# A change to a kernel

A Trainium2 kernel in Tile. Each change is traced through the code before it is run; then its result is given, and at the end why.

## The inputs

From the reference program:

~~~python
D_MODEL = 1024
BATCH = 1
SEQ = 512
DEPTH = 2
CHUNK = 64
N_MIXERS = 2
N_HEADS = 16
HEAD_DIM = D_MODEL // N_HEADS
IDX_HEADS = 8
IDX_DIM = 64
TOPK_MAX = 256
Q_BLOCK = 128
ROPE_THETA = 10000.0
SSM_GROUP = 16
N_GROUPS = D_MODEL // SSM_GROUP
SSM_STATE = 64
D_FF = 2816
CONV_W = 3
EPS = 1e-6
NEG = -1e30
N_ATTN = (DEPTH + 1) // 2
N_SSM = DEPTH // 2
IN_COLS = 3 * D_MODEL + IDX_HEADS * IDX_DIM + IDX_DIM + IDX_HEADS
kernel_name = "chunk_causal_dsa_s5_hybrid"
_drawn_inputs = setup_inputs
def setup_inputs(seed: int = 0) -> dict:
    key = jax.random.key(seed)
    ks = jax.random.split(key, 32)
    D = D_MODEL
    f32 = jnp.float32
    nrm = lambda k, shape, s: jax.random.normal(k, shape, f32) * s
    x = nrm(ks[0], (BATCH, SEQ, D), 1.0)
    c = nrm(ks[1], (BATCH, D), 1.0)
    offsets = jax.random.randint(ks[2], (BATCH, 1), 0, 4096, dtype=jnp.int32)
    positions = (offsets + jnp.arange(SEQ, dtype=jnp.int32)[None, :]).astype(jnp.int32)
    n_idx = jnp.arange(SSM_STATE, dtype=f32)
    return {
        "x": x,
        "c": c,
        "positions": positions,
        "ada_w": nrm(ks[3], (DEPTH, D, 6 * D), 0.5 * D ** -0.5),
        "ada_b": nrm(ks[4], (DEPTH, 6 * D), 0.02),
        "norm_mix": 1.0 + nrm(ks[5], (DEPTH, D), 0.02),
        "norm_ffn": 1.0 + nrm(ks[6], (DEPTH, D), 0.02),
        "attn_w_in": nrm(ks[7], (N_ATTN, D, IN_COLS), D ** -0.5),
        "attn_q_gain": 1.0 + nrm(ks[8], (N_ATTN, HEAD_DIM), 0.02),
        "attn_k_gain": 1.0 + nrm(ks[9], (N_ATTN, HEAD_DIM), 0.02),
        "attn_w_out": nrm(ks[10], (N_ATTN, D, D), D ** -0.5),
        "ssm_a_re": -0.5 * jnp.exp(nrm(ks[11], (N_SSM, N_GROUPS, SSM_STATE), 0.05)),
        "ssm_a_im": math.pi * n_idx + nrm(ks[12], (N_SSM, N_GROUPS, SSM_STATE), 0.05),
        "ssm_log_dt": jax.random.uniform(ks[13], (N_SSM, N_GROUPS), f32, math.log(1e-3), math.log(1e-1)),
        "ssm_b_re": nrm(ks[14], (N_SSM, N_GROUPS, SSM_STATE, SSM_GROUP), (2 * SSM_GROUP) ** -0.5),
        "ssm_b_im": nrm(ks[15], (N_SSM, N_GROUPS, SSM_STATE, SSM_GROUP), (2 * SSM_GROUP) ** -0.5),
        "ssm_c_re": nrm(ks[16], (N_SSM, N_GROUPS, SSM_GROUP, SSM_STATE), SSM_STATE ** -0.5),
        "ssm_c_im": nrm(ks[17], (N_SSM, N_GROUPS, SSM_GROUP, SSM_STATE), SSM_STATE ** -0.5),
        "ssm_d": nrm(ks[18], (N_SSM, D), 1.0),
        "ssm_w_glu": nrm(ks[19], (N_SSM, D, 2 * D), D ** -0.5),
        "ffn_w_up": nrm(ks[20], (DEPTH, D, 2 * D_FF), D ** -0.5),
        "ffn_conv_w": nrm(ks[21], (DEPTH, CONV_W, 2 * D_FF), CONV_W ** -0.5),
        "ffn_conv_b": nrm(ks[22], (DEPTH, 2 * D_FF), 0.02),
        "ffn_w_down": nrm(ks[23], (DEPTH, D_FF, D), D_FF ** -0.5),
    }
def setup_inputs(seed=0):
    import zlib
    import numpy as np
    out = dict(_drawn_inputs(seed))
    spreads = {}
    factors = {'norm_mix': 8.0,
     'norm_ffn': 6.197,
     'attn_q_gain': 8.0,
     'attn_k_gain': 8.0,
     'ssm_a_re': 64.0,
     'ssm_a_im': 36.752,
     'ssm_log_dt': 42.792,
     'ssm_b_re': 51.272,
     'ssm_b_im': 48.576,
     'ssm_c_re': 52.368,
     'ssm_c_im': 49.304,
     'ffn_conv_b': 6.877}
    for name, (base, spread) in spreads.items():
        noise = np.random.default_rng([zlib.crc32(name.encode()), seed]).standard_normal(out[name].shape)
        drawn = base * np.exp(spread * noise) if base else spread * noise
        out[name] = __import__('jax').numpy.asarray(drawn.astype(out[name].dtype))
    for name, factor in factors.items():
        out[name] = (out[name] * factor).astype(out[name].dtype)
    return out
~~~

## The kernel

This version passes the check below. Parts that the changes do not touch are left out, as marked.

~~~python
import math
from contextlib import ExitStack
import numpy as np
import concourse.bass as bass
import concourse.tile as tile
from concourse import mybir
from concourse._compat import with_exitstack
F32 = mybir.dt.float32
F32R = mybir.dt.float32r
BF = mybir.dt.bfloat16
I32 = mybir.dt.int32
AF = mybir.ActivationFunctionType
# ... lines 13 to 15 left out
P = 128
L = 512
D = 1024
NB = 4
KT = 8
# ... lines 21 to 24 left out
EPS = 1e-6
# ... lines 26 to 29 left out
PI1 = 6.28125
PI2 = float(np.float32(int((TWO_PI - PI1) * 2 ** 17) / 2 ** 17))
PI3 = float(np.float32(TWO_PI - PI1 - PI2))
# ... lines 33 to 39 stand in the diff
    def __init__(self, e, m, fn, a, k, dma):
        self.e, self.m, self.fn, self.a, self.k, self.dma = e, m, fn, a, k, dma
        ap = [v for v in (*a, *k.values()) if isinstance(v, bass.AP)]
# ... lines 43 to 56 left out
def size(ap):
    n = 1
    for s in ap.shape[1:]:
        n *= s
    return n
def in_psum(ap):
    return ap.space == PSUM
def run_bytes(ap):
    n = 4
    for step, cnt in reversed(list(ap.ap)[1:]):
        if step * 4 != n:
# ... lines 68 to 86 stand in the diff
        return 0.44, 0.0
    psum = any(in_psum(v) for v in (out, *ins))
    if op.e == "V":
# ... lines 90 to 123 left out
    return op.e == "V" or op.m != "tensor_scalar"
class Alt:
    def __init__(self, *ops):
        self.ops = ops
class Task:
    __slots__ = ("gen", "prio", "ops", "cond", "n", "ready", "name", "alts")
class Sched:
    def __init__(self):
        self.now = 0.0
        self.free = {e: 0.0 for e in ("PE", "V", "S", "G", "SP")}
# ... lines 134 to 142 left out
    def spawn(self, gen, prio):
        t = Task()
        self.n += 1
        t.gen, t.prio, t.ops, t.cond, t.n, t.ready, t.name, t.alts = gen, prio, None, None, self.n, 0.0, gen.__name__, ()
        self.tasks.append(t)
        self.advance(t)
# ... lines 149 to 229 left out
    def issue(self, t):
        for op in t.ops:
            f = op.e
            for ap in op.ins:
# ... lines 234 to 240 stand in the diff
                    busy, lat, self.fam = busy + 1.3, lat + 1.3, fam
            if op.dma:
                run = min(run_bytes(v) for v in (*op.outs, *op.ins))
                nbytes = 4 * size(op.outs[0]) * op.outs[0].shape[0]
# ... lines 245 to 256 left out
        t.ops = None
        self.advance(t)
    def behind(self, e, prio=5):
        return max(self.free[e], self.now) + sum(took(o)[0] for t in self.tasks if t.ops and t.ops[0].e == e
                                                 and t.ready < self.now + 1.5 and self.prio(t) < prio for o in t.ops)
    def prio(self, t):
        return t.prio() if callable(t.prio) else t.prio
    def run(self):
        while self.tasks:
# ... lines 266 to 278 left out
            for t in self.tasks:
                if t.ops:
                    for op in t.alts[1:]:
                        e, p = t.ops[0].e, (self.prio(t), t.n)
                        behind = max(self.free[e], t.ready, self.held(t.ops[0]))
# ... lines 284 to 304 left out
class Res:
    def __init__(self, sched, pool, tag, n, cols):
        self.s, self.pool, self.tag, self.n, self.cols = sched, pool, tag, n, cols
        self.slots = [0.0] * n
        self.used = 0
    def free(self):
        return self.n - self.used
    def get(self, name, shape=None, dtype=F32):
        assert self.slots, (self.tag, name)
        self.used += 1
        self.slots.sort()
        at = self.slots.pop(0)
        ap = self.pool.tile(shape or [P, self.cols], dtype, tag=self.tag, bufs=self.n, name=name)
        self.s.rec[ap.tensor.name] = {(0, P, 0, 1 << 40, ()): [at, 0.0, ""]}
        return ap
    def put(self, *tiles):
        for ap in tiles:
            self.used -= 1
            assert self.used >= 0
            self.slots.append(self.s.last(ap.tensor.name))
@with_exitstack
def tile_kernel(ctx: ExitStack, tc, t, out):
    nc = tc.nc
    Z = Sched()
    V, S, G, PE, SP = (Engine(k, e) for k, e in (
        ("V", nc.vector), ("S", nc.scalar), ("G", nc.gpsimd), ("PE", nc.tensor), ("SP", nc.sync)))
    families = {AF.Silu: "silu", AF.Exp: "exp", AF.Gelu_apprx_tanh: "gelu", AF.Sigmoid: "sigmoid"}
    Z.fam = "silu"
    Z.funcs = lambda op: next((families[v] for v in op.a if isinstance(v, AF) and v in families), None)
    const = ctx.enter_context(tc.tile_pool(name="const", bufs=1))
    qpool = ctx.enter_context(tc.tile_pool(name="quads", bufs=1))
    rpool = ctx.enter_context(tc.tile_pool(name="rows", bufs=1))
    tpool = ctx.enter_context(tc.tile_pool(name="tmps", bufs=1))
    small = ctx.enter_context(tc.tile_pool(name="small", bufs=2))
    psum = ctx.enter_context(tc.tile_pool(name="psum", bufs=8, space=PSUM))
    dram = ctx.enter_context(tc.tile_pool(name="dram", bufs=1, space=bass.MemoryType.DRAM))
    ctx.enter_context(tc.manual_schedule())
    quad = Res(Z, qpool, "quad", QUADS, 1024)
    tmp = Res(Z, tpool, "tmp", TMPS, 512)
    bank = Res(Z, psum, "bank", 8, 512)
    state = {"side": 0, "side_max": 3, "units": 0, "done": 0}
    flags = set()
    spawn = Z.spawn
    def has(*f):
        return lambda: all(i in flags for i in f)
    def need(banks=0, tmps=0, quads=0):
        return lambda: (state["side"] + banks <= state["side_max"] and bank.free() >= banks
                        and tmp.free() >= tmps and quad.free() >= quads)
    def sbank(name):
        state["side"] += 1
        return bank.get(name)
    def sput(*b):
        state["side"] -= len(b)
        bank.put(*b)
# ... lines 359 to 366 stand in the diff
    dm = sm_b[:, 96:112]
    cw = sm_b[:, 112:376].rearrange("p (l m t) -> p l m t", l=2, t=3)
    cb = sm_b[:, 376:464].rearrange("p (l m) -> p l m", l=2)
    cond = const.tile([P, KT], F32)
    cond_r = const.tile([P, KT, 32], F32)
    ones = const.tile([P, 32], F32)
    nhalf = const.tile([P, 32], F32)
    mods = const.tile([P, 2, 6, KT], F32)
    acol = const.tile([P, 4, KT], F32)
# ... lines 376 to 380 left out
    def DM(dst, src):
        return SP.dma_start(dst, src)
    class Stream:
# ... lines 384 to 389 left out
        def loads(self):
            while self.nd < len(self.plan):
                yield lambda: (self.nd < min(self.stop, self.i + self.ahead)
                               and (quad.free() > self.room or (self.nd <= self.i and quad.free())))
                src, n = self.plan[self.nd]
# ... lines 395 to 415 left out
        def get(self):
            i = self.i
            self.i += 1
            if i not in self.ready:
                yield lambda: i in self.ready
            return self.ready.pop(i)
# ... lines 422 to 426 left out
    for ch in range(2):
# ... lines 428 to 441 left out
    for ch in range(4):
        plan += [(t["w_glu"][ch, kk], 1024) for kk in range(4)]
    ffn1 = len(plan)
    plan += ffn_plan(1)
    WS = Stream(plan)
    def ada_src(layer, grp, k, v):
        o = (2 * grp + v) * D
# ... lines 449 to 454 stand in the diff
        yield DS(brow, t["ada_rows"][layer, grp])
        return brow
    def ada_end(layer, grp, acc, brow):
        yield need(tmps=1)
        rows = tmp.get("rows")
        yield V.tensor_add(rows, acc, brow)
        tmp.put(brow)
        sput(acc)
        yield need(banks=1)
        tr = sbank("adat")
        yield [PE.transpose(tr[:, j * P:(j + 1) * P], rows[:, j * P:(j + 1) * P], ident) for j in range(4)]
        for v in range(2):
            dst = mods[:, layer, 2 * grp + v, :].rearrange("p (c j) -> p c j", c=2)
            src = tr.rearrange("p (j c r) -> p c j r", j=4, c=4)[:, 2 * v:2 * v + 2, :, 0]
            yield V.tensor_copy(dst, src)
        sput(tr)
        for v in range(2):
            vec = 2 * grp + v
            if vec in (1, 4):
# ... lines 474 to 479 stand in the diff
            yield DM(gate_d[layer, grp - 1], rows[64 * o:64 * o + 64:32, :])
        tmp.put(rows)
        if grp:
            yield need(quads=3)
            g = quad.get("gate")
            yield DM(g, gate_d[layer, grp - 1:grp].rearrange("o h n -> o (h n)").to_broadcast([P, D]))
            gates[layer, vec] = g
        flags.add(("ada", layer, grp))
    def ada_first():
# ... lines 489 to 503 left out
        yield need(tmps=1)
# ... lines 505 to 507 left out
        for c in range(4):
# ... lines 509 to 518 left out
            rows = tmp.get("rows")
# ... lines 520 to 535 left out
    def ada_sum(layer, grp, room, on_pe=0):
        yield need(quads=3 + room)
# ... lines 538 to 633 left out
    E0 = {}
    def rstd_of(ss, n, scale, add=EPS):
        v = small.tile([P, n], F32, tag=f"rs_v{n}", bufs=8, name="rs_v")
        yield V.tensor_scalar(v, ss, scale, add, op0=ALU.mult, op1=ALU.add)
        r = small.tile([P, n], F32, tag=f"rs_r{n}", bufs=8, name="rs_r")
        yield G.tensor_tensor(r, v, nhalf[:, :n], op=ALU.pow)
        return r
    def squares(b, lo, hi):
        yield need(tmps=1)
        jk = tmp.get("jk", [P, 1024], BF)
        ss = small.tile([P, 1], F32, tag="ss", bufs=8, name="ss")
        yield S.activation(jk[:, :hi - lo], x[:, b, lo:hi], AF.Square, accum_out=ss)
        tmp.put(jk)
        return ss
    def first_half(b):
        ss = yield from squares(b, 0, 512)
        e = small.tile([P, 1], F32, tag="e0", bufs=8, name="e0")
        yield V.tensor_scalar(e, ss, 1.0 / D, EPS, op0=ALU.mult, op1=ALU.add)
        E0[b] = e
    def norm_rows(b):
        half = b in E0
        ss = yield from squares(b, 512 if half else 0, D)
        r = yield from rstd_of(ss, 1, 1.0 / D, E0.pop(b) if half else EPS)
        yield need(quads=1)
        xn = quad.get("xn")
        yield V.tensor_scalar(xn, x[:, b], r, None, op0=ALU.mult)
        return xn
    def norm_block(b, ni, sh, H, key):
        xn = yield from norm_rows(b)
        for hf in range(2):
            yield need(banks=1, tmps=1)
            pt = sbank("nt")
            ht = tmp.get("ht", [P, 4, P])
            yield [PE.transpose(pt[:, j * P:(j + 1) * P], xn[:, (4 * hf + j) * P:(4 * hf + j + 1) * P], ident)
                   for j in range(4)]
            bs = slice(b * P, (b + 1) * P)
            for j in range(4):
                k = 4 * hf + j
                yield S.activation(ht[:, j], pt[:, j * P:(j + 1) * P], AF.Identity, scale=acol[:, ni, k:k + 1],
                                   bias=sh[:, k:k + 1])
            sput(pt)
            ks = slice(4 * hf, 4 * hf + 4)
            yield V.tensor_copy(H[:, ks, 0, bs], ht)
            yield V.tensor_sub(H[:, ks, 1, bs], ht, H[:, ks, 0, bs])
            tmp.put(ht)
            flags.add((key, hf, b))
        quad.put(xn)
        flags.add((key, b))
    def norm_first(b, xT):
        xn = yield from norm_rows(b)
        for hf in range(2):
# ... lines 685 to 688 left out
            for i in range(2):
                dst = xT[2 * hf + i][:, :, b * P:(b + 1) * P]
                src = pt[:, 256 * i:256 * i + 256].rearrange("p (k n) -> p k n", k=2)
# ... lines 692 to 695 left out
    def mod_first(xT, H):
        for c in range(4):
            yield has(("ada0", c), *[("xT", b) for b in range(NB)])
            for i in range(2):
                k = 2 * c + i
                yield S.activation(xT[c][:, i], xT[c][:, i], AF.Identity, scale=acol[:, 0, k:k + 1],
                                   bias=mods[:, 0, 0, k:k + 1])
# ... lines 703 to 708 left out
    def sincos(pool, ang, shape, tag):
        k = pool.tile(shape, F32, tag=tag + "k", bufs=1, name="sck")
        yield V.tensor_scalar(k, ang, 1.0 / TWO_PI, MAGIC, op0=ALU.mult, op1=ALU.add)
        yield V.tensor_scalar(k, k, MAGIC, None, op0=ALU.subtract)
# ... lines 713 to 715 left out
        yield V.scalar_tensor_tensor(r, k, -PI3, r, op0=ALU.mult, op1=ALU.add)
        yield V.tensor_scalar(r, r, 3.1415925, -3.1415925, op0=ALU.min, op1=ALU.max)
        s = pool.tile(shape, F32, tag=tag + "s", bufs=1, name="scs")
        yield S.activation(s, r, AF.Sin)
        c = pool.tile(shape, F32, tag=tag + "c", bufs=1, name="scc")
        yield S.activation(k, r, AF.Sin, scale=0.5)
# ... lines 722 to 728 stand in the diff
    ap_ = attn_ctx.enter_context(tc.tile_pool(name="attn", bufs=1))
    rC = ap_.tile([P, NB, 3, 64], F32)
    rS = ap_.tile([P, NB, 3, 64], F32)
    mask_all = ap_.tile([P, 10 * P], BF)
    maskb = [mask_all[:, P * b * (b + 1) // 2:P * (b + 1) * (b + 2) // 2] for b in range(NB)]
    wi = ap_.tile([P, NB, 8], F32)
# ... lines 735 to 748 left out
    def tables():
        yield has("smalls")
        pos = ap_.tile([P, NB], F32)
# ... lines 752 to 765 left out
    IX = {}
    def idx_post(ci):
        def post(b, ps):
# ... lines 769 to 787 left out
            js = range(2) if ci else range(3) if b else range(2, 3)
# ... lines 789 to 799 left out
    def idx_gemm(hh, hl):
        yield has(*[("xT", b) for b in range(NB)])
        groups = [(b, ci) for b in range(NB) for ci in range(2) if b or not ci]
        acc = {}
        for kk in range(4):
# ... lines 805 to 808 left out
            for i, (b, ci) in order:
# ... lines 810 to 818 left out
                if k == KT - 1:
                    spawn(idx_post(ci)(b, acc[b, ci]), 2)
            for v in w:
                quad.put(*v)
    def topk():
        yield has(*[("idx", ci, b) for ci in range(2) for b in range(NB) if b or not ci])
        for b in range(1, NB):
# ... lines 826 to 847 stand in the diff
                yield V.max(top, sc[:, :Wd])
                yield V.match_replace(sc[:, :Wd], top, sc[:, :Wd], GONE)
            yield V.tensor_scalar(maskb[b], sc[:, :Wd], -1e38, NEG, op0=ALU.is_gt, op1=ALU.mult)
            yield V.memset(maskb[b][0:64, Wd - 64:Wd], NEG)
            tmp.put(sc)
            flags.add(("mask", b))
# ... lines 854 to 858 left out
    def kq_post(q):
        def post(b, ps):
            v = ps.rearrange("p (h d) -> p h d", d=64)
            yield need(tmps=3)
            ss = small.tile([P, 8], F32, tag="ssq", bufs=8, name="ssq")
# ... lines 864 to 898 left out
    def unit(q, b, j):
        Wd = (b + 1) * P
        bs = slice(b * P, (b + 1) * P)
        kT, qT = KQ[q]
        h0 = 4 * q + 2 * j
# ... lines 904 to 906 left out
        yield need(banks=2, tmps=4)
# ... lines 908 to 923 left out
        for e in range(2):
            yield need(banks=1)
            pt = sbank("pt")
            yield [PE.transpose(pt[:, kb * P:(kb + 1) * P], s[e][:, kb * P:(kb + 1) * P], ident) for kb in range(b + 1)]
            tmp.put(s[e])
            yield Alt(S.copy(pT[e][:, :Wd], pt[:, :Wd]), V.tensor_copy(pT[e][:, :Wd], pt[:, :Wd]))
            sput(pt)
        yield need(banks=1)
        po = sbank("po")
# ... lines 933 to 939 stand in the diff
        yield V.tensor_sub(o[:, 1, bs], po[:, :P], o[:, 0, bs])
        sput(po)
        state["units"] -= 1
        flags.add(("o", h0 // 2, b))
        state["done"] += 1
    def attention():
        left = [(q, b, j) for q in range(4) for b in range(NB) for j in range(2)]
        left.sort(key=lambda u: (u[0] // 2, u[1], u[0]))
# ... lines 948 to 961 left out
    def release_q(q):
        yield has(*[("o", 2 * q + j, b) for j in range(2) for b in range(NB)])
        quad.put(*KQ[q])
        if q % 2:
            yield has(*[("o", 2 * q - 2 + j, b) for j in range(2) for b in range(NB)])
            quad.put(*VT[q // 2])
    def ada0():
        for g in (1, 2):
            yield from ada_sum(0, g, 1, ADA_PE[0])
    def resid(layer, vec, ch, then=None, half=False):
        def post(b, ps):
            gate = gates[layer, vec]
            yield need(tmps=1)
            r = tmp.get("rt")
            yield V.tensor_mul(r, ps, gate[:, ch * 512:(ch + 1) * 512])
            bank.put(ps)
            xs = x[:, b, ch * 512:(ch + 1) * 512]
            E = V if ch else G
            yield E.tensor_add(xs, xs, r)
            tmp.put(r)
            if half:
                yield from first_half(b)
            elif then:
                yield from then(b)
        return post
    def to_ffn(layer, Hs):
        return lambda b: norm_block(b, 2 * layer + 1, mods[:, layer, 3, :], Hs, ("f", layer))
    def ffn(layer, Hs, then, last, hready, mid=None):
        yield has("conv")
        A = {}
        vals = {}
        def up_post(m, ps):
            yield need(tmps=1)
            cv = tmp.get("cv")
            w = cw[:, layer, m]
            yield S.activation(cv, ps, AF.Identity, scale=w[:, 2:3], bias=cb[:, layer, m:m + 1])
# ... lines 998 to 1013 left out
        def up(m, group, parts):
# ... lines 1015 to 1017 left out
            for pt in range(parts):
                for g in range(group):
# ... lines 1020 to 1028 left out
                    for k in range(KT):
                        ws = slice(k * P, (k + 1) * P)
                        h0, h1 = Hs[:, k, 0, pt * n:(pt + 1) * n], Hs[:, k, 1, pt * n:(pt + 1) * n]
# ... lines 1032 to 1058 left out
    C_d = dram.tile([4, 2, P, 8, 128], F32, name="c_d")
    K_d = [dram.tile([P, 16, P], F32, name=f"k_d{q}") for q in range(4)]
    P1_d = dram.tile([4, P, 8, 2, P], F32, name="p1_d")
    T_d = dram.tile([4, 3, P, 512], F32, name="t_d")
# ... lines 1063 to 1074 left out
        def tile(self, shape, dtype, tag=None, bufs=1, name=None):
            n = math.prod(shape[1:])
            tag = tag or name
            if tag not in self.tags:
                self.tags[tag] = self.at
                self.at += 128 if tag.startswith("cm") else n
            o = self.tags[tag]
            v = self.whole[:, o:o + n]
            return v.rearrange("p (a b) -> p a b", a=shape[1]) if len(shape) == 3 else v
# ... lines 1084 to 1157 left out
    def store_tables(qt, T):
        for i in range(3):
            yield DM(T_d[qt, i], T[i].rearrange("p j c -> p (j c)"))
        tmp.put(*T)
        flags.add(("tables", qt))
    def store_ops(qt, jq, p1, C, ks, dB):
        for g2 in range(2):
            r32 = slice(64 * g2, 64 * g2 + 32)
            yield V.tensor_add(ks[r32, jq, 0:16], ks[r32, jq, 0:16], dB[r32, jq])
# ... lines 1167 to 1175 stand in the diff
        if jq.start:
            yield has(("stored", qt, 0))
            for s in range(8):
                for g2 in range(2):
                    yield DM(K_d[qt][16 * s:16 * s + 16, 8 * g2:8 * g2 + 8, 16 * s:],
                             ks[64 * g2:64 * g2 + 16, :, :P - 16 * s])
# ... lines 1182 to 1185 left out
        yield need(quads=2)
        zq = quad.get("zq", [P, 8, P])
        yield G.memset(zq, 0.0)
        for qt in range(4):
# ... lines 1190 to 1192 left out
    def build_tables(bp):
        ep, d8 = BC["ep"], BC["d8"]
        for qt in range(4):
            js = slice(8 * qt, 8 * qt + 8)
            yield need(tmps=5)
            T = [tmp.get(f"T{i}", [P, 8, 64]) for i in range(3)]
# ... lines 1199 to 1207 left out
    def build_ops(bp):
        coef, pw, pr = BC["coef"], BC["pw"], BC["pr"]
        for qt in range(4):
            js = slice(8 * qt, 8 * qt + 8)
# ... lines 1212 to 1235 left out
            for hq in range(2):
# ... lines 1237 to 1268 left out
                kb = sbank("kb")
                ops = []
                for ih in range(2):
                    for i in range(2):
                        for g2 in range(2):
                            rows = slice(64 * g2, 64 * g2 + 64)
                            for ip in range(2):
                                ii = 2 * ih + ip
                                jj = 4 * hq + ii
# ... lines 1278 to 1282 left out
                yield ops
                jq = slice(4 * hq, 4 * hq + 4)
                for g2 in range(2):
                    for ip in range(2):
                        qd = 64 * g2 + 32 * ip
                        yield S.copy(ks[64 * g2:64 * g2 + 32, jq.start + ip:jq.stop:2],
# ... lines 1289 to 1320 stand in the diff
    TT = {}
    rooms = {}
    X8 = []
    U = []
    HG = {}
    SP_ = {}
    def new_x8():
        xu = rpool.tile([P, 2, 4096], F32, tag="R", bufs=1, name="XU")
        X8.append(xu[:, 0].rearrange("p (s f) -> p s f", s=8))
        for i in range(2):
            rooms[3 * (1 - i)] = xu[:, i].rearrange("p (q j n) -> p q j n", q=4, j=8)
# ... lines 1332 to 1393 stand in the diff
                              start=True, stop=True, tile_position=(0, 64 * g2))
                    for jj in range(js.start, js.stop) for i in range(2) for g2 in range(2)]
        def turn(js):
            c = slice(64 * js.start, 64 * js.stop)
            yield V.tensor_mul(tt[0][:, c], St[0][:, c], T[0][:, c])
            yield V.tensor_mul(tt[1][:, c], St[1][:, c], T[1][:, c])
            yield addsub(True, tt[0][:, c], tt[0][:, c], tt[1][:, c])
            yield V.tensor_mul(tt[2][:, c], St[1][:, c], T[0][:, c])
            yield V.tensor_mul(tt[3][:, c], St[0][:, c], T[1][:, c])
            yield addsub(False, tt[2][:, c], tt[2][:, c], tt[3][:, c])
        def turn_back(js):
            c = slice(64 * js.start, 64 * js.stop)
# ... lines 1406 to 1441 stand in the diff
        for h in range(2):
            yield need(banks=1)
            py = sbank("py")
            ops = []
            for jj in range(4):
                j8 = 4 * h + jj
# ... lines 1448 to 1456 stand in the diff
            sput(py)
        flags.add(("y", q))
# ... lines 1459 to 1465 stand in the diff
            yield need(banks=1)
            pg = sbank("pg")
            yield [PE.transpose(pg[:, tt_ * P:(tt_ + 1) * P], gy[:, 4 * th_ + tt_].rearrange("p j c -> p (j c)"), ident)
                   for tt_ in range(4)]
            for g2 in range(2):
                src = pg.rearrange("p (t g c) -> p t g c", t=4, g=2)[:, :, g2]
                dh = Hq[g2][:, 0].rearrange("p (c t) -> p t c", t=8)[:, 4 * th_:4 * th_ + 4]
                dl = Hq[g2][:, 1].rearrange("p (c t) -> p t c", t=8)[:, 4 * th_:4 * th_ + 4]
                yield S.copy(dh, src)
                yield V.tensor_sub(dl, src, dh)
            sput(pg)
        quad.put(gy)
# ... lines 1478 to 1490 stand in the diff
        sg[b] = tmp.get("sg")
        yield S.activation(sg[b], ps, AF.Sigmoid)
        bank.put(ps)
    def a_post(ch, then):
        def post(b, ps):
            yield lambda: b in sg
            s_ = sg.pop(b)
            yield V.tensor_mul(s_, ps, s_)
            bank.put(ps)
            yield G.tensor_mul(s_, s_, gates[1, 2][:, ch * 512:(ch + 1) * 512])
            xs = x[:, b, ch * 512:(ch + 1) * 512]
            yield V.tensor_add(xs, xs, s_)
            tmp.put(s_)
            if ch:
# ... lines 1505 to 1508 left out
    def main():
        yield has("consts")
        H = new_H()
# ... lines 1512 to 1518 left out
        IX["k"] = tmp.get("kiT")
        yield from idx_gemm(hh, hl)
        state["side_max"] = 3
        flags.add(("mask", 0))
        spawn(topk(), 1.5)
# ... lines 1524 to 1530 stand in the diff
                yield lambda: quad.free() >= 4
                KQ[q] = [quad.get("kT", [P, 2, L]), quad.get("qT", [P, 2, L])]
                yield from gemm(KT, 512, hh, hl, kq_post(q))
            else:
                yield lambda: quad.free() >= 4
# ... lines 1536 to 1541 left out
        yield from gemm(KT, 512, oh[0], oh[1], resid(0, 2, 0, None, True), tail=4,
                        bready=lambda b: all(("o", k, b) in flags for k in range(KT)))
# ... lines 1544 to 1547 left out
        yield from gemm(KT, 512, oh[0], oh[1], resid(0, 2, 1, to_ffn(0, HF)), tail=8)
        quad.put(*[OT[k] for k in range(KT)], gates[0, 2])
        yield has("constants")
        attn_ctx.close()
        bctx = ExitStack()
        bp = bctx.enter_context(tc.tile_pool(name="build", bufs=1))
# ... lines 1554 to 1560 stand in the diff
        WS.stop = WS.hold = glu0
        yield from ffn(0, HF, to_ssm, False, lambda n: (("f", 0), n // P - 1) in flags, mid)
        yield has(*[("xd", b) for b in range(NB)])
        yield has(*[(k, q) for k in ("built", "tables") for q in range(4)], ("ada", 1, 0))
        quad.put(gates[0, 5])
# ... lines 1566 to 1579 stand in the diff
        WS.stop = WS.hold = len(plan)
        state["side_max"] = 4
        gh = ((lambda k, b: HG[k // 2][k % 2][:, 0, b * P:(b + 1) * P]),
              (lambda k, b: HG[k // 2][k % 2][:, 1, b * P:(b + 1) * P]))
        H1 = None
        for ch in range(2):
# ... lines 1586 to 1605 left out
    Z.warm = warm
# ... lines 1607 to 1610 left out
def layout(inp):
# ... lines 1612 to 1614 left out
    def fp(a, axis=-1):
        a = np.moveaxis(a, axis, -1)
        s = a.shape
        a = np.swapaxes(a.reshape(s[:-1] + (-1, 32, 16)), -1, -2).reshape(s)
        return np.moveaxis(a, -1, axis)
# ... lines 1620 to 1644 left out
    def gp(a):
        a = a.reshape((32, 2, 64) + a.shape[2:])
        return np.moveaxis(a, 0, 2).reshape((128, 32) + a.shape[3:])
    ldt = np.broadcast_to(f("ssm_log_dt")[0][:, None], (64, 64))
    r["ssm_a"] = np.stack([gp(f("ssm_a_re")[0]), gp(f("ssm_a_im")[0]), gp(ldt)], 1)
    r["ssm_b"] = np.stack([gp(f("ssm_b_re")[0]), gp(f("ssm_b_im")[0])], 1)
    r["ssm_c"] = np.stack([gp(f("ssm_c_re")[0].transpose(0, 2, 1)), gp(f("ssm_c_im")[0].transpose(0, 2, 1))], 1)
# ... lines 1652 to 1660 stand in the diff
    r["ident"] = np.eye(128, dtype=np.float32)
    r["inv_freq"] = (10000.0 ** (-np.arange(32) / 32)).astype(np.float32)[None]
    wide = lambda n: np.broadcast_to(r.pop(n).reshape(1, -1), (128, r_size[n]))
# ... lines 1664 to 1673 stand in the diff
    return {k: c(v) for k, v in r.items()}
def unlayout(o):
    return np.ascontiguousarray(np.swapaxes(o.reshape(o.shape[:-1] + (2, 16, 32)), -1, -2).reshape(o.shape))
# ... lines 1677 to 1689 left out
~~~

## The check

Each version is built for the chip and then run in the instruction-level simulator with its race detector on. The run must end, and the outputs must be finite and agree with the reference within bounds. A version can fail by a data race, a semaphore race, a deadlock, NaN or inf, wrong values, a read of memory that it has not written, or a refusal by the build. The simulator fills memory that was never written with NaN and refuses most reads of bytes that still belong to an earlier tile. Tile gives a tile its slot at its first write; tiles of one tag take their slots in the order in which the code first writes them, while other ready work may be reordered; a deadlock over slots is found when the kernel is built.

## Change 1, to the kernel above

~~~diff
--- before.py
+++ after.py
@@ -33,7 +33,9 @@
 IDX_COLS = (320, 264)
 QUADS = 27
 TMPS = 12
-SMALL_A, SMALL_B = 364, 464
+TMPS2 = 15
+Q_ROOM = (2, 6, 6, 4)
+SMALL_A, SMALL_B = 332, 464
 ADA_PE = (8, 8)
 class Op:
     __slots__ = ("e", "m", "fn", "a", "k", "outs", "ins", "dma", "ready")
@@ -68,19 +70,21 @@
             break
         n *= cnt
     return n
-def took(op):
+def took(op, alone=False):
     out, ins = op.outs[0], op.ins
     n = max(size(v) for v in (out, *ins[:1]))
     if op.e == "PE":
         lhs, rhs = op.a[1], op.a[2]
         if op.m == "transpose":
-            t = 0.109 * size(out) / P if size(out) >= 64 else 0.06
+            t = 0.109
             return t, t + 0.2
         cols, w = size(rhs), size(lhs)
         if rhs.dtype == F32R:
             t = 0.013 + cols * 4.167e-4
         else:
             f = (64 if rhs.shape[0] <= 64 else P) / P * (32 if w <= 32 else 64 if w <= 64 else P) / P
+            if alone and f < 1:
+                f = 1.2
             t = max(0.056, f * cols * 4 * 4.167e-4 + 0.008)
         return t, max(t, cols * 4.167e-4 * (1 if rhs.dtype == F32R else 4)) + 0.2
     if op.dma:
@@ -234,7 +238,7 @@
                 assert ap.space == bass.MemoryType.DRAM or any(
                     v[2] for v in self.rec.get(ap.tensor.name, {}).values()), ("read before it is written", ap.tensor.name)
             start = max(self.free[f], t.ready, self.held(op))
-            busy, lat = took(op)
+            busy, lat = took(op, len(t.ops) == 1)
             if f == "S" and not op.dma and self.funcs is not None:
                 fam = self.funcs(op)
                 if fam is not None and fam != self.fam:
@@ -359,8 +363,8 @@
     x = const.tile([P, NB, D], F32)
     sm_a = const.tile([P, SMALL_A], F32, name="sm_a")
     sm_b = const.tile([P, SMALL_B], F32, name="sm_b")
-    ccol, gains, pos_f, inv, gm = sm_a[:, 0:8], sm_a[:, 8:40], sm_a[:, 40:44], sm_a[:, 44:76], sm_a[:, 76:108]
-    qkg, ident = sm_a[:, 108:236], sm_a[:, 236:364]
+    ccol, gains, pos_f, inv = sm_a[:, 0:8], sm_a[:, 8:40], sm_a[:, 40:44], sm_a[:, 44:76]
+    qkg, ident = sm_a[:, 76:204], sm_a[:, 204:332]
     gains = gains.rearrange("p (v k) -> p v k", v=4)
     qkg = qkg.rearrange("p (i d) -> p i d", i=2)
     prm = sm_b[:, 0:96].rearrange("p (i j) -> p i j", i=3)
@@ -449,6 +453,7 @@
         return t["ada_w"][layer, k * P:(k + 1) * P, o:o + D]
     gates = {}
     gate_d = dram.tile([2, 2, 2, 512], F32, name="gate_d")
+    mod_d = dram.tile([2, 2, 512], F32, name="mod_d")
     def ada_bias(layer, grp):
         yield need(tmps=1)
         brow = tmp.get("brow")
@@ -474,6 +479,8 @@
                 i = 2 * layer + (vec == 4)
                 yield V.scalar_tensor_tensor(acol[:, i, :], mods[:, layer, vec, :], 1.0, gains[:, i, :],
                                              op0=ALU.add, op1=ALU.mult)
+        if layer and not grp:
+            yield DM(mod_d.rearrange("v h n -> (v h) n"), rows[::32, :])
         if grp:
             vec = 3 * grp - 1
             o = vec - 2 * grp
@@ -722,7 +729,6 @@
         yield V.tensor_mul(c, k, k)
         yield V.tensor_scalar(c, c, -2.0, 1.0, op0=ALU.mult, op1=ALU.add)
         return s, c
-    aU = const.tile([P, 2, 64], F32, name="aU")
     keep_ctx = ExitStack()
     keep = keep_ctx.enter_context(tc.tile_pool(name="keep", bufs=1))
     attn_ctx = ExitStack()
@@ -826,22 +832,24 @@
             Wd = (b + 1) * P
             yield need(tmps=2)
             sc = tmp.get("score")
-            for h in range(8):
-                yield need(banks=1, tmps=1)
-                pl = sbank("pl")
-                rl = tmp.get("relu")
-                qt = IX["q"][h // 4]
-                rows = slice(64 * (h % 2), 64 * (h % 2) + 64)
-                yield PE.matmul(pl[:, :Wd], qt[rows, (h % 4) // 2, b * P:(b + 1) * P], IX["k"][rows, :Wd],
-                                start=True, stop=True)
-                yield S.activation(rl[:, :Wd], pl[:, :Wd], AF.Relu, scale=0.125)
-                sput(pl)
-                if h == 0:
-                    yield V.tensor_scalar(sc[:, :Wd], rl[:, :Wd], wi[:, b, h:h + 1], None, op0=ALU.mult)
-                else:
-                    yield V.scalar_tensor_tensor(sc[:, :Wd], rl[:, :Wd], wi[:, b, h:h + 1], sc[:, :Wd],
-                                                 op0=ALU.mult, op1=ALU.add)
-                tmp.put(rl)
+            for h0 in range(0, 8, 2):
+                yield need(banks=2, tmps=2)
+                pl = [sbank("pl") for _ in range(2)]
+                rl = [tmp.get("relu") for _ in range(2)]
+                qt = IX["q"][h0 // 4]
+                rows = [slice(64 * e, 64 * e + 64) for e in range(2)]
+                yield [PE.matmul(pl[e][:, :Wd], qt[rows[e], (h0 % 4) // 2, b * P:(b + 1) * P], IX["k"][rows[e], :Wd],
+                                 start=True, stop=True) for e in range(2)]
+                for e in range(2):
+                    h = h0 + e
+                    yield S.activation(rl[e][:, :Wd], pl[e][:, :Wd], AF.Relu, scale=0.125)
+                    sput(pl[e])
+                    if h == 0:
+                        yield V.tensor_scalar(sc[:, :Wd], rl[e][:, :Wd], wi[:, b, h:h + 1], None, op0=ALU.mult)
+                    else:
+                        yield V.scalar_tensor_tensor(sc[:, :Wd], rl[e][:, :Wd], wi[:, b, h:h + 1], sc[:, :Wd],
+                                                     op0=ALU.mult, op1=ALU.add)
+                    tmp.put(rl[e])
             yield V.memset(sc[0:64, Wd - 64:Wd], NEG)
             for _ in range(16):
                 top = small.tile([P, 8], F32, tag="top", bufs=2, name="top")
@@ -933,7 +941,7 @@
         yield [PE.matmul(po[64 * e:64 * e + 64, :P],
                          VT[q // 2][kb // 2][:, kb % 2, ((h0 + e) % 8) * 64:((h0 + e) % 8 + 1) * 64],
                          pT[e][:, kb * P:(kb + 1) * P], start=(kb == 0), stop=(kb == b), tile_position=(0, 64 * e))
-               for e in range(2) for kb in range(b + 1)]
+               for kb in range(b + 1) for e in range(2)]
         tmp.put(*pT)
         o = OT[h0 // 2]
         yield S.copy(o[:, 0, bs], po[:, :P])
@@ -1167,9 +1175,7 @@
         for h in range(2):
             yield DM(P1_d[qt, :, jq.start + 2 * h:jq.start + 2 * h + 2], p1[h])
         for i in range(2):
-            for g2 in range(2):
-                r64 = slice(64 * g2, 64 * g2 + 64)
-                yield DM(C_d[qt, g2, 64 * i:64 * i + 64, jq], C[i][r64, :, 1:].rearrange("p j k c -> p j (k c)"))
+            yield DM(C_d[qt, i, :, jq], C[i][:, :, 1:].rearrange("p j k c -> p j (k c)"))
         quad.put(*C)
         tmp.put(*p1)
         flags.add(("stored", qt, jq.start))
@@ -1289,32 +1295,32 @@
                                      kb[qd:qd + 32, :2 * P].rearrange("p (a b) -> p a b", a=2))
                 sput(kb)
                 spawn(store_ops(qt, jq, p1, C, ks, dB), 2.5)
-    def ada1():
-        for grp in range(3):
-            yield from ada_sum(1, grp, 5, ADA_PE[1])
-            if grp == 0:
-                yield need(tmps=4)
-                rp, ex = tmp.get("rep", [P, 4, P]), tmp.get("ex", [P, 2, KT, 32])
-                yield DM(rp, t["ssm_rep"])
-                for i, col in enumerate((acol[:, 2, :], mods[:, 1, 0, :])):
-                    yield V.tensor_mul(ex[:, i], col[:, :, None].to_broadcast([P, KT, 32]),
-                                       gm[:, None, :].to_broadcast([P, KT, 32]))
-                yield need(banks=1)
-                pb = sbank("aU")
-                ops = []
-                for i in range(2):
-                    ev = ex[:, i].rearrange("p (h c) g -> p c h g", h=2)
-                    for c in range(4):
-                        ops.append(PE.matmul(pb[:, 64 * i:64 * i + 64], rp[:, c], ev[:, c], start=(c == 0),
-                                             stop=(c == 3)))
-                yield ops
-                tmp.put(rp, ex)
-                yield V.tensor_copy(aU.rearrange("p i g -> p (i g)"), pb[:, :P])
-                sput(pb)
+    def ada1(*groups):
+        for grp in groups:
+            yield from ada_sum(1, grp, 2 if grp else 5, ADA_PE[1])
+    ROWS = {}
+    def mod_rows():
+        yield has(("ada", 1, 0))
+        yield need(quads=5)
+        a, sh = quad.get("arow"), quad.get("shrow")
+        gr = quad.get("grow")
+        yield DM(gr, t["gain_row"])
+        for v, r in ((0, sh), (1, a)):
+            yield DM(r, mod_d[v:v + 1].rearrange("o h n -> o (h n)").to_broadcast([P, D]))
+        yield V.scalar_tensor_tensor(a, a, 1.0, gr, op0=ALU.add, op1=ALU.mult)
+        quad.put(gr)
+        ROWS["a"], ROWS["s"] = a, sh
     def to_ssm(b):
-        xn = yield from norm_rows(b)
+        ss = yield from squares(b, 512, D)
+        r = yield from rstd_of(ss, 1, 1.0 / D, E0.pop(b))
+        yield lambda: "s" in ROWS
+        yield need(quads=1)
+        xn = quad.get("xn")
         for h in range(2):
-            yield DM(X8[0][64 * h + 16 * b:64 * h + 16 * b + 16], xn[:, 512 * h:512 * h + 512])
+            c = slice(512 * h, 512 * h + 512)
+            yield V.scalar_tensor_tensor(xn[:, c], x[:, b, c], r, ROWS["a"][:, c], op0=ALU.mult, op1=ALU.mult)
+            yield Alt(*[E.tensor_add(xn[:, c], xn[:, c], ROWS["s"][:, c]) for E in (V, G)])
+            yield DM(X8[0][64 * h + 16 * b:64 * h + 16 * b + 16], xn[:, c])
         quad.put(xn)
         flags.add(("xd", b))
     OPS = {}
@@ -1332,62 +1338,53 @@
     def load_ops():
         for q in range(4):
             yield has(("built", q))
-            if q:
-                yield (has(("u", 7)) if q == 3 else has(*[("xd", b) for b in range(NB)]))
-            qn = (2, 12, 12, 4)[q]
-            yield need(quads=qn)
+            if q == 2:
+                yield has(*[("xd", b) for b in range(NB)])
+            if q == 3:
+                yield has(*[("u", m) for m in range(8)])
+            yield need(quads=Q_ROOM[q])
             p1 = [quad.get("p1", [P, 4, 2, P]) for _ in range(2)]
+            for i in range(2):
+                yield DM(p1[i], P1_d[q, :, 4 * i:4 * i + 4])
+            if q == 0:
+                yield need(tmps=7)
+            else:
+                yield lambda: SP_ and SP_["tmpS"].free() >= 3
+            res = SP_["tmpS"] if q else tmp
+            T = [res.get(f"T{i}") for i in range(3)]
+            for i in range(3):
+                yield DM(T[i], T_d[q, i])
+            TT[q] = T, res
             if q not in rooms:
+                yield need(quads=4)
                 r = [quad.get("op", [P, 8, P]) for _ in range(4)]
             else:
                 r = [rooms[q][:, i] for i in range(4)]
-            for i in range(2):
-                yield DM(p1[i], P1_d[q, :, 4 * i:4 * i + 4])
             Kt, CA = r[:2], r[2:]
             for i in range(2):
                 yield DM(Kt[i], K_d[q][:, 8 * i:8 * i + 8])
             for i in range(2):
                 yield DM(CA[i], C_d[q, i])
             OPS[q] = p1, CA, Kt, (q not in rooms)
-            if q == 0:
-                yield need(tmps=7)
-                yield from load_table(0, tmp)
-    def load_table(q, res):
-        T = [res.get(f"T{i}") for i in range(3)]
-        for i in range(3):
-            yield DM(T[i], T_d[q, i])
-        TT[q] = T, res
-    def load_tables():
-        for q in range(1, 4):
-            yield lambda: SP_["tmpS"].free() >= 3
-            yield from load_table(q, SP_["tmpS"])
-    def u_oct(o):
+    def u_four(m):
         yield has("x8l")
         yield need(banks=1)
         pu = sbank("pu")
-        rows = slice(64 * (o // 4), 64 * (o // 4) + 64)
-        xg = X8[0][rows].rearrange("c s (k g) -> c (s k) g", g=32)
-        yield [PE.transpose(pu[:, 64 * g:64 * g + 64], xg[:, :, 8 * (o % 4) + g], ident[rows, rows]) for g in range(8)]
-        us = U[o // 2][:, 8 * (o % 2):8 * (o % 2) + 8]
-        if Z.behind("S", 1.5) + 3.4 < Z.behind("V", 1.5) + 0.7:
-            for g in range(8):
-                yield S.activation(us[:, g], pu[:, 64 * g:64 * g + 64], AF.Identity,
-                                   scale=aU[:, 0, 8 * o + g:8 * o + g + 1], bias=aU[:, 1, 8 * o + g:8 * o + g + 1])
-            sput(pu)
-        else:
-            yield V.tensor_mul(us, pu.rearrange("p (g c) -> p g c", g=8),
-                               aU[:, 0, 8 * o:8 * o + 8, None].to_broadcast([P, 8, 64]))
-            sput(pu)
-            yield Alt(*[E.tensor_add(us, us, aU[:, 1, 8 * o:8 * o + 8, None].to_broadcast([P, 8, 64])) for E in (V, G)])
-        flags.add(("u", o))
+        xg = X8[0].rearrange("c s (k g) -> c (s k) g", g=32)
+        yield [PE.transpose(pu[:, P * i:P * i + P], xg[:, :, 4 * m + i], ident) for i in range(4)]
+        src = pu.rearrange("p (g h c) -> p h g c", g=4, h=2)
+        for h in range(2):
+            dst = U[2 * h + m // 4][:, 4 * (m % 4):4 * (m % 4) + 4]
+            yield Alt(S.copy(dst, src[:, h]), V.tensor_copy(dst, src[:, h]))
+        sput(pu)
+        flags.add(("u", m))
     def ssm_quarter(q):
         yield lambda: q in OPS and q in TT and (q == 0 or ("s", q - 1) in flags)
         p1, CA, Kt, own = OPS[q]
         T, tres = TT[q]
-        yield has(("u", 2 * q))
         parts = [slice(0, 8)] if q else [slice(0, 4), slice(4, 8)]
         def addsub(t_add, o, a, b):
-            return Alt(*[(E.tensor_add if t_add else E.tensor_sub)(o, a, b) for E in (V, G)])
+            return Alt(*[(E.tensor_add if t_add else E.tensor_sub)(o, a, b) for E in ((G, V) if q else (V, G))])
         def states(js):
             return [PE.matmul(St[i][64 * g2:64 * g2 + 64, jj * 64:jj * 64 + 64],
                               p1[jj // 4][:, jj % 4, i, 64 * g2:64 * g2 + 64], U[q][:, 2 * jj + g2],
@@ -1406,36 +1403,32 @@
             def sh(a):
                 return a.rearrange("p (j c) -> p j c", j=8)[:, js, :63]
             for i in range(2):
-                yield V.tensor_tensor_scan(z[i][:, c], T[2][:, c], tt[2 * i][:, c], 0.0, op0=ALU.mult, op1=ALU.add)
-            yield V.tensor_mul(uu[0][:, c], z[0][:, c], T[0][:, c])
-            yield V.tensor_mul(u2[0][:, c], z[1][:, c], T[1][:, c])
-            yield V.tensor_mul(uu[1][:, c], z[1][:, c], T[0][:, c])
-            yield V.tensor_mul(u2[1][:, c], z[0][:, c], T[1][:, c])
-            for g2 in range(2):
-                r64 = slice(64 * g2, 64 * g2 + 64)
-                yield addsub(False, X[g2][0:64, js, 1:], sh(uu[0])[r64], sh(u2[0])[r64])
-                yield V.tensor_add(X[g2][64:P, js, 1:], sh(uu[1])[r64], sh(u2[1])[r64])
-        yield need(banks=2, tmps=8)
+                yield V.tensor_tensor_scan(St[i][:, c], T[2][:, c], tt[2 * i][:, c], 0.0, op0=ALU.mult, op1=ALU.add)
+            yield V.tensor_mul(tt[0][:, c], St[0][:, c], T[0][:, c])
+            yield V.tensor_mul(tt[1][:, c], St[1][:, c], T[1][:, c])
+            yield addsub(False, X[0][:, js, 1:], sh(tt[0]), sh(tt[1]))
+            yield V.tensor_mul(tt[2][:, c], St[1][:, c], T[0][:, c])
+            yield V.tensor_mul(tt[3][:, c], St[0][:, c], T[1][:, c])
+            yield addsub(True, X[1][:, js, 1:], sh(tt[2]), sh(tt[3]))
+        res = SP_["tmpS"] if q % 2 else tmp
+        yield need(banks=2)
+        yield lambda: res.free() >= 6
         St = [sbank("sre") for _ in range(2)]
-        tt = [tmp.get(f"t{i}") for i in range(4)]
-        X = [tmp.get(f"X{i}", [P, 8, 64]) for i in range(2)]
-        u2 = [tmp.get(f"v{i}") for i in range(2)]
+        tt = [res.get(f"t{i}") for i in range(4)]
+        X = [res.get(f"X{i}", [P, 8, 64]) for i in range(2)]
+        for i in range(2):
+            yield G.memset(X[i][:, :, 0], 0.0)
         for n, js in enumerate(parts):
-            if n or q:
-                yield has(("u", 2 * q + 1))
+            yield has(*[("u", 4 * (q % 2) + m) for m in range(js.start // 2, js.stop // 2)])
             yield states(js)
             yield from turn(js)
-        sput(*St)
         quad.put(*p1)
         flags.add(("s", q))
-        z = [tt[1], tt[3]]
-        uu = [tt[0], tt[2]]
-        for i in range(2):
-            yield G.memset(X[i][:, :, 0], 0.0)
         for js in parts:
             yield from turn_back(js)
+        sput(*St)
         flags.add(("x", q))
-        tmp.put(*tt, *u2)
+        res.put(*tt)
         tres.put(*T)
         yield lambda: quad.free() >= 1
         gy = quad.get("gy", [P, 8, 8, 16])
@@ -1448,9 +1441,11 @@
                 for g2 in range(2):
                     ops.append(PE.matmul(py[64 * g2:64 * g2 + 64, jj * P:(jj + 1) * P], U[q][:, 2 * j8 + g2],
                                          Kt[g2][:, j8], start=True, stop=False, tile_position=(0, 64 * g2)))
-                for g2 in range(2):
-                    ops.append(PE.matmul(py[64 * g2:64 * g2 + 64, jj * P:(jj + 1) * P], X[g2][:, j8], CA[g2][:, j8],
-                                         start=False, stop=True, tile_position=(0, 64 * g2)))
+                for i in range(2):
+                    for g2 in range(2):
+                        r = slice(64 * g2, 64 * g2 + 64)
+                        ops.append(PE.matmul(py[r, jj * P:(jj + 1) * P], X[i][r, j8], CA[i][r, j8],
+                                             start=False, stop=(i == 1), tile_position=(64 * g2, 64 * g2)))
             yield ops
             yield S.activation(gy[:, :, 4 * h:4 * h + 4].rearrange("p t j c -> p j t c"),
                                py.rearrange("p (j t c) -> p j t c", j=4, t=8), AF.Gelu_apprx_tanh)
@@ -1459,7 +1454,7 @@
         quad.put(U[q])
         if own:
             quad.put(*Kt, *CA)
-        tmp.put(*X)
+        res.put(*X)
         yield lambda: quad.free() >= 2
         Hq = [quad.get("H", [P, 2, L], F32R) for _ in range(2)]
         for th_ in range(2):
@@ -1478,13 +1473,12 @@
         HG[q] = Hq
         flags.add(("g", q))
     def ssm():
-        for o in range(4):
-            spawn(u_oct(o), 1 + 0.01 * o)
+        for m in range(8):
+            spawn(u_four(m), 1 + 0.02 * m)
         for q in range(4):
             spawn(ssm_quarter(q), 1 + 0.1 * q)
-        yield has(("s", 0))
-        for o in range(4, 8):
-            spawn(u_oct(o), 1 + 0.05 * o)
+        return
+        yield
     sg = {}
     def b_post(b, ps):
         yield need(tmps=1)
@@ -1524,7 +1518,7 @@
         for q in range(4):
             spawn(release_q(q), 0)
         spawn(attention(), 0)
-        spawn(ada0(), 2.2)
+        spawn(ada0(), 3.9)
         WS.pool = True
         for kind, q in (("kq", 0), ("kq", 1), ("v", 0), ("kq", 2), ("kq", 3), ("v", 1)):
             if kind == "kq":
@@ -1554,7 +1548,8 @@
         state["side_max"] = 4
         spawn(build_ops(bp), 2.5)
         spawn(build_tables(bp), 2.6)
-        spawn(ada1(), 4)
+        spawn(ada1(0), 4)
+        spawn(mod_rows(), 4)
         def mid():
             new_x8()
             spawn(load_ops(), 3)
@@ -1566,14 +1561,15 @@
         bctx.close()
         keep_ctx.close()
         flags.add("x8l")
+        quad.put(*ROWS.values())
         spc = ExitStack()
         sp = spc.enter_context(tc.tile_pool(name="sp", bufs=1))
         state["side_max"] = 7
-        SP_["tmpS"] = Res(Z, sp, "tmpS", 9, 512)
+        SP_["tmpS"] = Res(Z, sp, "tmpS", TMPS2, 512)
         yield lambda: quad.free() >= 4
         U.extend(quad.get("U", [P, 16, 64]) for _ in range(4))
-        spawn(load_tables(), 2)
         spawn(ssm(), 1)
+        spawn(ada1(1, 2), 9)
         yield has(("s", 1))
         WS.stop = WS.hold = glu0 + 2
         yield has(("g", 0))
@@ -1652,9 +1648,6 @@
     r["ssm_d"] = f("ssm_d").reshape(32, 2, 16).transpose(1, 0, 2)
     p = np.arange(128)
     r["ssm_dmask"] = ((p % 32)[:, None] == np.arange(16)).astype(np.float32)
-    ch = 4 * np.arange(4)[None, :, None] + (p // 32)[:, None, None]
-    r["ssm_rep"] = (ch == (p % 16)[None, None]).astype(np.float32)
-    r["ssm_gmask"] = ((p % 32)[:, None] == np.arange(32)).astype(np.float32)
     wg = fp(f("ssm_w_glu")[0]).reshape(4, 8, 2, 16, 2, 2, 512).transpose(0, 2, 1, 3, 4, 5, 6).reshape(4, 2, 128, 2, 2, 512)
     wg = wg.transpose(4, 3, 0, 2, 1, 5)[:, ::-1]
     r["w_glu"] = wg.reshape(4, 4, 128, 1024)
@@ -1664,10 +1657,10 @@
     r_size = {n: r[n].size for n in ("inv_freq", "qk_gain")}
     flat = lambda n: c(r.pop(n)).reshape(128, -1)
     pos = c(r.pop("positions")).astype(np.int32).view(np.float32)
-    r["small_a"] = np.concatenate([flat("c"), flat("norm_gain"), pos, wide("inv_freq"), flat("ssm_gmask"),
-                                   wide("qk_gain"), flat("ident")], 1)
+    r["small_a"] = np.concatenate([flat("c"), flat("norm_gain"), pos, wide("inv_freq"), wide("qk_gain"), flat("ident")], 1)
     r["small_b"] = np.concatenate([flat("ssm_a"), flat("ssm_dmask"), flat("conv_w"), flat("conv_b")], 1)
     r["ada_w0"] = r["ada_w"][0, :, :2048].reshape(4, 2, 128, 2, 4, 256).transpose(4, 0, 2, 1, 3, 5).reshape(4, 4, 128, 1024)
+    r["gain_row"] = np.broadcast_to(fp(f("norm_mix")[1])[None], (128, 1024))
     b = r.pop("ada_b")
     r["ada_rows"] = np.repeat(b.reshape(2, 3, 4, 512), 32, axis=2)
     r["ada_first"] = np.repeat(b[0, :2048].reshape(2, 4, 2, 128).transpose(0, 2, 1, 3).reshape(4, 4, 128), 32, axis=0)
~~~

### Trace

1. Hunks in order.
 - Constants: `TMPS2 = 15`, `Q_ROOM`, `SMALL_A` 364 to 332.
 - `took`: cost model only.
 - `sm_a` views re-cut, `gm` dropped.
 - New DRAM tile `mod_d`, written in `ada_end`.
 - `aU` dropped.
 - `topk`: heads in pairs, two `pl` banks and two `relu` tmps.
 - `unit`: the loops over `kb` and `e` swapped.
 - `store_ops`: `C_d` indexed by `i` instead of `g2`.
 - `ada1(*groups)`, new `mod_rows`, and `to_ssm` applies scale and shift.
 - `load_ops` absorbs the table loads. `u_four` replaces `u_oct`.
 - `ssm_quarter`: scans into PSUM `St`, X by real/imaginary part, 64-row matmuls, tmps from `tmp` or `tmpS`.
 - `main`: ada priorities, release of ROWS, `tmpS` 9 to 15 slots.
 - `layout`: `ssm_rep` and `ssm_gmask` go, `gain_row` comes.

2. Does `sm_a` match the host array? 8+32+4+32+128+128 = 332. The views end at 8, 40, 44, 76, 204, 332, and the host concatenates c, norm_gain, pos, inv_freq, qk_gain, ident in that order. It matches.

3. `mod_d`: `rows[::32, :]` takes partitions 0, 32, 64, 96. `ada_rows` repeats four rows of 512 by 32, and the copy into `mods` takes column groups `2 * v:2 * v + 2`, so the four rows are (v, h). The destination `(v h) n` agrees. `mod_rows` waits on `("ada", 1, 0)`, added after that DMA is issued, and the DRAM tile carries the write-read dependency. v=0 is shift, v=1 is scale; `a = (a + 1) * gr` repeats the `acol` rule. `gain_row` goes through `fp`, which gives the column order of x (16 rows of 32 inside each 512). Values agree.

4. `topk`: for h0=0, 2, 4, 6, rows 0:64 and 64:128 feed two different banks, so the two row tiles never share a bank. `need(banks=2, tmps=2)` precedes the gets, and no bank is held across that wait. `score` is one held tmp; `relu` tiles return in the same trip. The order of h is unchanged. No fault.

5. `unit`: are two accumulation groups now open in one bank? Yes. e=0 writes partitions 0-63 and e=1 writes 64-127. By the Trainium skill's PSUM page, `first_mm` clears only the bank's written quadrants, and groups in different quadrants are independent. Both have 128 rows, so they are column tiles rather than different row tiles. Closed by `po[64 * e:64 * e + 64, :P]`.

6. `C_d[qt, i, :, jq]` is [128, 4, 128]; the source is [128, 4, 8·16]. Reads `CA[i] <- C_d[q, i]` now have partitions (g2, n). X[i] has the same partitions, because St is written at `64 * g2`. Both matmul operands start at 64·g2 and the output too, matching `tile_position=(64 * g2, 64 * g2)`. Row tile 0 writes quadrants 0-1 and row tile 1 writes 2-3; the measured collision needs the same bank × quadrant. The U matmul of a g2 starts the group, i=0 and i=1 accumulate, and the last stops it. The next jj's start clears bits of groups already finished. Legal.

7. `turn_back`: the scan writes St in PSUM as fp32 from two SBUF inputs, which VectorE may do. Each later multiply has one PSUM input, `St[i]`, and one SBUF input. Is `tt[0]` overwritten too early? Both scans read tt[0] and tt[2] before the multiplies write them. GpSimd can only take the adds, whose operands are tt and X in SBUF. X column 0 comes from `G.memset`, columns 1: from the adds, so every column read is written. `sput(*St)` comes after the last read.

8. `u_four`: input [128 (h, chunk), 128 (s, k)], s stride 512 = 16·32, so the merge is legal. For m=0, group 32h+i goes to `U[2h][:, i]`; for m=5, to `U[2h+1][:, 4:8]`; for m=7, to `U[2h+1][:, 12:16]`. A quarter's wait, `4 * (q % 2) + m` over 0-1 and 2-3 for q=0, or 0-3, covers exactly the groups 2·jj+g2 that it reads.

9. X8 and room 3 are the same bytes, `xu[:, 0]`. Load q=3 waits for all eight `u` flags, each set after the copies out of the transposes. The overwrite is ordered after the reads.

10. `to_ssm` calls `E0.pop(b)` without the old test. The ffn lines that would fill E0 through `half=True` are left out, so this stays open. ROWS is awaited before xn is taken, and ROWS is returned only after all four `xd`.

11. `tmpS`: T of q=1, 2, 3 takes 9, q=1's tt and X take 6, total 15. Quarter 3 needs 6; after x1, q=1 returns 4+3 = 7. `load_ops` needs only 3 at a time. No slot cycle. `tmp` holds T0 (3) and q=0's 6, with 3 left for ada; q=2 waits until x0.

12. Between `need(banks=2)` and `res.free() >= 6` the banks are not reserved. Could `bank.get` find none? Only if the second wait blocks. q=0 and q=1 find 6 free in their pools. q=2 blocks only if s1 precedes x0, and q=3 only if s2 precedes x1; the earlier quarter has the better priority. Possible, not forced.

13. `ada1(1, 2)` now starts after `x8l` at priority 9, while `a_post` reads `gates[1, 2]`. Any wait for `("ada", 1, 1)` lies in left-out lines; the groups load while four quarters run.

14. SBUF bytes per partition.
 - Quads 27·4096 = 110592; tmps 12·2048 = 24576; XU 32768.
 - Printed constants: 16384+1328+1856+32+1024+128+128+384+128 = 21392.
 - `tmpS` 15·2048 = 30720.
 - Sum 220048, plus small tiles of about 2 KiB.

 The SBUF page gives 224 KiB = 229376 active, and about 208 KiB = 212992 when 16 KiB is kept as software-DGE descriptor scratch. The sum is over the second and under the first. Printed `DM` loads go through `SP.dma_start`, which needs no such rings, but the lines that set up the builder and its scratch are left out. With the default scratch the build would refuse the pool; without it there is room. This is the largest open doubt.

15. Weighing. The index changes all agree, and the new PSUM accesses are legal. Of the open items, the space sum is met at build; the unreserved banks and the late gates are both dependent on schedule. The riskiest new access is the row-tiled pair into `py`, closed by `tile_position=(64 * g2, 64 * g2)` with disjoint quadrants. The forecast is a narrow pass, with a refusal for space as the main alternative.

Verdict before the run: it passes the check (chance of passing: 56 in 100).

### Result

The version was refused by the build.

~~~text
ValueError: Not enough space for pool "sp" with 30 kb per partition, max_allocated=0 in MemoryType.SB. There was 20.375 kb per partition left
  Pool allocated at kernel.py:1566
  line 1680, in kernel: tile_kernel(tc, t, out)
~~~

## Trying a fix

Step 14 found this fault: pool `sp` asks for 30 kb, which is `TMPS2 = 15` slots of 2 KiB, and only 20.375 kb was left. A repair needs at most 10 slots and an order for them. Cutting `QUADS` or `TMPS` instead would disturb phases that already build.

~~~diff
--- before.py
+++ after.py
@@ -34,5 +34,5 @@
 QUADS = 27
 TMPS = 12
-TMPS2 = 15
+TMPS2 = 9
 Q_ROOM = (2, 6, 6, 4)
 SMALL_A, SMALL_B = 332, 464
@@ -1347,13 +1347,6 @@
             for i in range(2):
                 yield DM(p1[i], P1_d[q, :, 4 * i:4 * i + 4])
-            if q == 0:
-                yield need(tmps=7)
-            else:
-                yield lambda: SP_ and SP_["tmpS"].free() >= 3
-            res = SP_["tmpS"] if q else tmp
-            T = [res.get(f"T{i}") for i in range(3)]
-            for i in range(3):
-                yield DM(T[i], T_d[q, i])
-            TT[q] = T, res
+            if q:
+                yield lambda: "tmpS" in SP_
             if q not in rooms:
                 yield need(quads=4)
@@ -1367,4 +1360,15 @@
                 yield DM(CA[i], C_d[q, i])
             OPS[q] = p1, CA, Kt, (q not in rooms)
+            if q == 0:
+                yield need(tmps=7)
+            else:
+                if q == 2:
+                    yield has(("s", 1))
+                yield lambda: SP_["tmpS"].free() >= 3
+            res = SP_["tmpS"] if q else tmp
+            T = [res.get(f"T{i}") for i in range(3)]
+            for i in range(3):
+                yield DM(T[i], T_d[q, i])
+            TT[q] = T, res
     def u_four(m):
         yield has("x8l")
@@ -1412,6 +1416,6 @@
             yield addsub(True, X[1][:, js, 1:], sh(tt[2]), sh(tt[3]))
         res = SP_["tmpS"] if q % 2 else tmp
-        yield need(banks=2)
-        yield lambda: res.free() >= 6
+        room = need(banks=2)
+        yield lambda: room() and res.free() >= 6
         St = [sbank("sre") for _ in range(2)]
         tt = [res.get(f"t{i}") for i in range(4)]
~~~

Nine slots take 18 kb of the 20.375. Quarter 1 holds three tables and six temporaries; `("s", 1)` keeps T of q=2 from taking them first. After x1 seven slots return, and quarter 3 gets its six once T of q=2 and X of q=1 are back. The joint wait keeps banks from vanishing while quarter 3 blocks. Risks are the later load of q=3 competing for quads, gates arriving late at priority 9, and numeric faults that the refusal hid. Chance of passing: 70 in 100.

The patched version passed the check.

The run confirms that the pool fits at `TMPS2 = 9` and that the patched order ends with right values; it was not run on a chip, and no hunk was tested alone. The patch cures the fault for the check. It gives up loading T of q=2 before `("s", 1)`, and with it the earlier start of q=3's loads. That cutting `QUADS` or `TMPS` would disturb phases was not run. `gates[1, 2]` in `a_post` still has no printed wait of its own.

## Why change 1 failed

An SBUF pool is refused when it asks for more than the pools still open beside it, each at its full size, leave. The message shows that rule, and the Trainium skill's SBUF page gives the limit, about 208 KiB usable per partition. Before the change nine slots took 18432 bytes. Dropping `aU` (512) and 32 columns of `sm_a` (128) freed only 640 against the 12288 that the six added slots cost.

On a chip. The build refuses this version, so no program exists and nothing reaches a chip.

The trace in hindsight. Step 14 formed the right sum, 220048, and saw it pass 212992, then left it open: "With the default scratch the build would refuse the pool; without it there is room." No printed line removes the scratch. The sum was 7056 over before any small tile was counted, yet step 15 forecast a pass against it.

Step 11's count of 15 is right, but fitting slots to demand says nothing about room for the slots. With nine slots the order of the takers matters, which the wait for `("s", 1)` supplies.

As for step 13's doubt about `gates[1, 2]`, the patched version passed with `a_post` unchanged. The patched version closes step 12's gap by waiting for banks and slots in one condition.

To carry over. When a change enlarges an SBUF pool, add up the pools open with it at their full size (every slot, free or held) against the roughly 208 KiB usable per partition on trn2, and forecast a refusal if the printed ones alone exceed it, unless a printed line gives the scratch back.
